# A change to a kernel

A Trainium2 kernel in raw Bass. Each change is traced through the code before it is run; then its result is given, and at the end why.

## The inputs

From the reference program:

~~~python
D_MODEL = 2048
BATCH = 1
SEQ = 256
DEPTH = 1
HEAD_DIM = 64
HEADS_PER_MIXER = 8
N_MIXERS = 4
MIX_WIDTH = N_MIXERS * HEADS_PER_MIXER * HEAD_DIM
D_FF = 4 * D_MODEL
QBLK = 128
EPS = 1e-6
NEG = -1e30
BIG = 1e30
N_BUCKETS = 32
MAX_EXACT = 16
MAX_DISTANCE = 4096
N_BIAS_HEADS = 3 * HEADS_PER_MIXER
NSA_KV_GROUPS = 2
NSA_Q_PER_GROUP = HEADS_PER_MIXER // NSA_KV_GROUPS
NSA_KV_WIDTH = NSA_KV_GROUPS * HEAD_DIM
NSA_CMP_LEN = 32
NSA_CMP_STRIDE = 16
NSA_CMP_HIDDEN = 256
NSA_SEL_LEN = 64
NSA_TOP_N = 16
NSA_WINDOW = 512
MOBA_BLOCK = 256
MOBA_TOPK = 3
LONGNET_PATTERNS = ((128, 1), (512, 4), (2048, 16))
GW = HEADS_PER_MIXER * HEAD_DIM
PROJ_SIZES = (
    GW, NSA_KV_WIDTH, NSA_KV_WIDTH, NSA_KV_WIDTH, NSA_KV_WIDTH, NSA_KV_WIDTH, NSA_KV_WIDTH, 3 * HEADS_PER_MIXER,
    GW, GW, GW,
    GW, GW, GW, HEADS_PER_MIXER,
    GW, GW, GW,
)
PROJ_WIDTH = 5920
DEPTH_2 = 2
CHUNK = 64
NEG_2 = -1e30
CONV_K = 4
HD_A = 128
W_A = D_MODEL // 2
H_A = W_A // HD_A
H_B = 4
def setup_inputs(seed=0):
    out = dict(first_inputs(seed))
    for name, value in second_inputs(seed + 1).items():
        if name != "x":
            out[name + "_2"] = value
    return out
def setup_inputs(seed=0):
    import zlib
    import numpy as np
    out = dict(_drawn_inputs(seed))
    spreads = {}
    factors = {'ev_qn_gain_2': 8.0,
     'ev_kn_gain_2': 8.0,
     'ev_rel_bias_2': 8.0,
     'od_conv_c_b_2': 6.641,
     'od_gate_b_2': 3.353,
     'od_onorm_2': 6.022}
    for name, (base, spread) in spreads.items():
        noise = np.random.default_rng([zlib.crc32(name.encode()), seed]).standard_normal(out[name].shape)
        drawn = base * np.exp(spread * noise) if base else spread * noise
        out[name] = jnp.asarray(drawn.astype(out[name].dtype))
    for name, factor in factors.items():
        out[name] = (out[name] * factor).astype(out[name].dtype)
    return out
~~~

## The kernel

This version passes the check below. Parts that the changes do not touch are left out, as marked.

~~~python
from contextlib import ExitStack
import math
import numpy as np
import concourse.bass as bass
from concourse import mybir
F32 = mybir.dt.float32
F32R = mybir.dt.float32r
BF16 = mybir.dt.bfloat16
ALU = mybir.AluOpType
ACT = mybir.ActivationFunctionType
AX = mybir.AxisListType.X
P = 128
T = 256
TT = T // P
# ... lines 15 to 18 left out
HD = 64
HEADS = 8
GRAN = 2
RAW_SLOTS = 6
# ... lines 23 to 27 left out
BIAS_W = 512
# ... lines 29 to 49 left out
    rows = np.arange(T).reshape(TT, P).T
# ... lines 51 to 70 left out
    col, batches, rows = {}, [[]], 0
# ... lines 72 to 90 left out
class Engine:
# ... lines 92 to 107 left out
    def op(self, make, after=(), signal=True, stream=False, alone=False):
        self.wait(*after)
        if self.chained and self.count and not (stream or alone):
            self.wait((self.sem, self.count))
        if not signal:
            make(self.e)
            return None
        self.count += 1
        if not stream:
            self.other = self.count
        make(self.e).then_inc(self.sem, 1)
        return (self.sem, self.count)
    def last(self):
        return (self.sem, self.count) if self.count else None
    def last_other(self):
        return (self.sem, self.other) if self.other else None
class Program:
    def __init__(self, nc, ctx, dram):
# ... lines 126 to 134 left out
        self.raw_sem = [self.semaphore(f"w_raw_landed{i}") for i in range(RAW_SLOTS)]
# ... lines 136 to 144 left out
        self.XB = (self.sbuf("xb_hi", [P, DC, T], F32R), self.sbuf("xb_lo", [P, DC, T], F32R))
        self.g_bank = [[self.psum(f"gemm{s}{t}") for t in range(TT)] for s in range(2)]
        self.g_read = [[None, None], [None, None]]
        self.bank = [self.psum(f"bank{i}") for i in range(4)]
# ... lines 149 to 152 left out
    def semaphore(self, name):
# ... lines 154 to 158 left out
    def dma(self, pairs, after=(), store=False):
# ... lines 160 to 168 left out
    def marks(self):
        return [e.last_other() for e in (self.pe, self.dve, self.act, self.pool)]
    def settle(self):
        marks = self.marks()
        yield
        yield
        for e in (self.pe, self.dve, self.act, self.pool):
            e.wait(*marks)
    def barrier(self, *more):
        marks = [*more, *[e.last_other() for e in (self.pe, self.dve, self.act, self.pool)]]
        for e in (self.pe, self.dve, self.act, self.pool):
            e.wait(*marks)
        return marks
# ... lines 182 to 188 left out
    def split_tile(self):
# ... lines 190 to 195 left out
        landed = (self.raw_sem[slot], 16 * (i // RAW_SLOTS + 1))
# ... lines 197 to 203 left out
    def gemm(self, name, x, xchunks, evacuate, room=None):
# ... lines 205 to 208 left out
        for g, (c0, w) in enumerate(groups):
            pair = self.n_group % 2
            self.n_group += 1
            banks = self.g_bank[pair]
# ... lines 213 to 264 left out
def idle(item, state):
    pass
def pipeline(items, stages, stride=2, until=None):
    state = [dict() for _ in items]
    for slot in range(stride * (len(items) - 1) + len(stages)):
        if until is not None and slot % stride == 0 and slot // stride < len(items):
            while not until(items[slot // stride]):
                yield
        for s in reversed(range(len(stages))):
            i = (slot - s) // stride
            if 0 <= i < len(items) and stride * i + s == slot:
                stages[s](items[i], state[i])
        yield
class Kernel(Program):
# ... lines 279 to 284 left out
        self.stat = self.sbuf("stat", [P, 256])
        self.spare = self.sbuf("spare", [P, T])
        self.arena = self.sbuf("arena", [P, ARENA])
        self.bank_read = [None] * 4
# ... lines 289 to 322 left out
    def c(self, name, rows=P, lo=0, hi=None):
        at, w = CONST_COLS[name]
        return self.const[0:rows, at + lo:at + (w if hi is None else hi)]
    def view(self, at, *dims, rows=P):
        n = int(np.prod(dims))
        assert at + n <= ARENA, (at, n)
        v = self.arena[0:rows, at:at + n]
        if len(dims) == 1:
            return v
        names = "abcd"[:len(dims)]
        return v.rearrange(f"p ({' '.join(names)}) -> p {' '.join(names)}", **{k: d for k, d in zip(names, dims)})
    def v(self, name, i=0, n=1):
        return self.vec[:, VEC_COL[name] + i:VEC_COL[name] + i + n]
# ... lines 336 to 338 left out
        rows = self.vector_rows()[0:n, 0, :]
# ... lines 340 to 344 left out
        bank, n = self.bank[3], DC
# ... lines 346 to 353 left out
        rows = self.vector_rows()
# ... lines 355 to 373 left out
        bank = self.bank[3]
# ... lines 375 to 391 left out
        for i, (h0, n) in enumerate(((0, 16), (16, 8))):
# ... lines 393 to 403 left out
    def to_x(self, src, n_chunks, x, chunk0, gain=None, after=(), banks=(2, 3), free=None):
        x_hi, x_lo = x
        xn = "A" if x is self.XA else "B"
        for e in (self.act, self.dve):
            e.wait(self.x_read.get(xn) if free is None else free)
        for c in range(0, n_chunks, 2):
            b = banks[(c // 2) % len(banks)]
            bank = self.bank[b]
            m = min(2, n_chunks - c)
            for j in range(m):
                for tt in range(TT):
                    t = self.pe.op(lambda e, j=j, tt=tt, c=c, bank=bank: e.transpose(
                        bank[:, (j * TT + tt) * P:(j * TT + tt + 1) * P], src(tt, c + j), self.c("ident")),
                        after=[self.bank_read[b], *after], signal=(j == m - 1 and tt == TT - 1))
            k = chunk0 + c
            if gain is None:
                hi = x_hi[:, k:k + m, :].rearrange("p a t -> p (a t)")
                lo = x_lo[:, k:k + m, :].rearrange("p a t -> p (a t)")
                r = self.act.op(lambda e, hi=hi, bank=bank, m=m: e.activation(hi, bank[:, 0:m * T], ACT.Copy), after=[t],
                                alone=True)
                d = self.dve.op(lambda e, hi=hi, lo=lo, bank=bank, m=m: e.tensor_tensor(
                    lo, bank[:, 0:m * T], hi.bitcast(F32), ALU.subtract), after=[r, t], alone=True)
            else:
                for j in range(m):
                    hi, g = x_hi[:, k + j, :], gain[:, c + j:c + j + 1]
                    piece = bank[:, j * T:(j + 1) * T]
                    r = self.act.op(lambda e, hi=hi, piece=piece, g=g: e.activation(hi, piece, ACT.Copy, scale=g),
                                    after=[t], alone=True)
                for j in range(m):
                    hi, lo, g = x_hi[:, k + j, :], x_lo[:, k + j, :], gain[:, c + j:c + j + 1]
                    piece = bank[:, j * T:(j + 1) * T]
                    d = self.dve.op(lambda e, hi=hi, lo=lo, piece=piece, g=g: e.scalar_tensor_tensor(
                        lo, piece, g, hi.bitcast(F32), ALU.mult, ALU.subtract), after=[r], alone=True)
            self.bank_read[b] = [r, d]
            for j in range(m):
                self.chunk_ready[xn, k + j] = [r, d]
            yield
    def squares(self, xs, ss, g, junk, after=()):
        for tt in range(TT):
# ... lines 443 to 445 left out
    def row_rstd(self, ss, out, after=()):
# ... lines 447 to 454 left out
    def feed(self, xs, g, gain, junk, after, free):
        run(self.to_x(lambda tt, c: xs[:, tt, g * 512 + c * P:g * 512 + (c + 1) * P], 4, self.XA, 4 * g,
                      gain=gain[:, 4 * g:4 * g + 4], after=after, banks=(0, 1, 2, 3), free=free))
        self.squares(xs, self.ss(1), g, junk, after=after)
    def lead_in(self, product, prepare, xs, gain, junk, r):
        ready = [prepare(0), prepare(1)]
        free = self.x_read.get("A", [])
# ... lines 462 to 469 left out
    def add_normed(self, y, x, grow_r):
        def prepare(g):
            cols = slice(g * 512, (g + 1) * 512)
# ... lines 473 to 476 left out
    def evac_normed(self, y, acc, grow, junk, after=()):
# ... lines 478 to 502 left out
    def behind(self, marks, evac, here=None):
        def evacuate(g, c0, w, banks, after):
            self.act.wait(*marks)
# ... lines 506 to 510 left out
    def landing(self, here):
        def landed(lo, hi):
            hit = [(min(b, hi) - max(a, lo), t) for a, b, t in here if a < hi and b > lo]
            return [t for n, t in hit] if sum(n for n, t in hit) == hi - lo else None
        return landed
    def evac_nsa(self, buf, r):
        plain = self.evac_copy(lambda tt, c0, w: buf[:, tt, c0:c0 + w], r)
        def evacuate(g, c0, w, banks, after):
# ... lines 519 to 521 left out
            for tt in range(TT):
                dst = buf[:, tt, 0:512].rearrange("p (r g d) -> p g r d", g=2, d=HD)
                src = banks[tt][:, :].rearrange("p (g r d) -> p g r d", g=2, d=HD)
                for g2 in range(2):
                    out.append(self.act.op(lambda e, g2=g2: e.activation(dst[:, g2], src[:, g2], ACT.Copy,
                                                                     scale=r[:, tt:tt + 1]),
# ... lines 528 to 530 left out
    def transposed_pairs(self, src, n, dst, scale=None, after=(), parts=P):
        for i in range(0, n, 2):
# ... lines 533 to 540 left out
            if scale is None or isinstance(scale, float):
                s = 1.0 if scale is None else scale
                r = self.act.op(lambda e, o=o, m=m, s=s: e.activation(o, self.bank[b][0:parts, 0:m * T], ACT.Copy,
                                                                      scale=s), after=[t])
# ... lines 545 to 550 left out
    def attention(self, heads, qk, bias, value, hd, finish, ready, pbuf):
# ... lines 552 to 569 left out
        def maximum(h, st):
# ... lines 571 to 573 left out
            dve.op(lambda e: e.tensor_reduce(m[:, 0:1], bank[:, 0:P], AX, ALU.max, negate=True), after=[st["s"]],
                   alone=True)
            st["mx"] = dve.op(lambda e: e.tensor_reduce(m[:, 1:2], bank[:, P:3 * P], AX, ALU.max, negate=True),
                              alone=True)
# ... lines 578 to 587 left out
        def turn(h, st):
# ... lines 589 to 594 left out
        def keep(h, st):
# ... lines 596 to 620 left out
    def block_one(self):
# ... lines 622 to 624 left out
        landed = []
        rows, got = self.load_first()
        for g in range(4):
            cols = slice(g * 512, (g + 1) * 512)
            landed.append(self.semaphore(f"x_landed{g}"))
            self.sp.e.dma_start(xin[:, :, cols], xd[:, :, cols]).then_inc(landed[g], 16)
        self.bank_read[3] = self.first_gain(rows, got)
# ... lines 632 to 641 left out
        self.barrier(self.bias_stored)
# ... lines 643 to 664 left out
        marks = self.marks()
        grow, got_g = self.gain_row("g_mix_post", 4096, marks)
        x1_here.append(self.dma([(x1[:, 1, :], xd[:, 1, :])], after=marks))
        junk = self.view(JUNK, 512)
# ... lines 669 to 674 left out
    def up(self, j):
        r = self.r(1)
        def evacuate(g, c0, w, banks, after):
# ... lines 678 to 680 left out
            out = [self.act.op(lambda e: e.activation(h[:, tt, :], banks[tt][:, :], ACT.Relu,
                                                      scale=r[:, tt:tt + 1]), alone=True,
                               after=[after, self.hid_read[b], self.r_ready]) for tt in range(TT)]
            squared = self.pool.op(lambda e: e.tensor_tensor(h, h, h, ALU.mult), after=out)
            free = self.down_done.get(j - 2, [])
            def turn(half):
                def emit():
                    run(self.to_x(lambda tt, c: h[:, tt, (2 * half + c) * P:(2 * half + c + 1) * P], 2, self.XB,
                                  8 * (j % 2) + 4 * g + 2 * half, after=[squared],
                                  banks=(half, 2 + half) if g else (2 + half, half), free=free))
# ... lines 691 to 695 left out
    def mlp(self, x, up):
# ... lines 697 to 707 left out
        junk = self.view(6144, 512)
        self.act.wait(self.pe.last_other(), self.pool.last_other())
# ... lines 710 to 760 left out
    def log_sigmoid(self, x, tmp, after=()):
# ... lines 762 to 767 left out
    def fox(self, buf, m):
# ... lines 769 to 775 left out
        for tt in range(TT):
# ... lines 777 to 781 left out
        self.bank_read[3] = r
# ... lines 783 to 789 left out
        def bias(h, i):
# ... lines 791 to 795 left out
    def sigmoid(self, out, x, after=()):
        t = self.act.op(lambda e: e.activation(out, x, ACT.Tanh, scale=0.5), after=after)
        return self.dve.op(lambda e: e.tensor_scalar(out, out, 0.5, 0.5, ALU.mult, ALU.add), after=[t])
    def nsa(self, buf, m):
# ... lines 800 to 802 left out
        gates = self.stat[:, 64:64 + TT * 24].rearrange("p (t g) -> p t g", t=TT)
# ... lines 804 to 806 left out
        rows = lambda name: dram[name][0].rearrange("(c p) n -> p c n", p=P)
# ... lines 808 to 830 left out
        yield from self.transposed_pairs(
            lambda tt, r: buf[:, tt, r * P:(r + 1) * P], 4, qT,
            scale=HD ** -0.5)
# ... lines 834 to 872 left out
        for which, x2 in enumerate(x2s):
# ... lines 874 to 923 left out
        half = nq // 2
        sbanks = [self.bank[g][:, 0:half * N_CMP].rearrange("p (q c) -> p q c", c=N_CMP) for g in range(2)]
        for tt in range(TT):
# ... lines 927 to 947 left out
        for tt in range(TT):
# ... lines 949 to 962 left out
        for tt in range(TT):
# ... lines 964 to 977 left out
        self.bank_read[2] = self.dve.last()
        self.s_free = [self.dve.last()] * 2
        self.bank_read[3] = self.dve.last()
        yield from self.mixer_out(o_sb, m)
    def turn_in_place(self, buf, col, scales, dst_bank, after=()):
        bank = self.bank[dst_bank]
# ... lines 984 to 992 left out
        self.bank_read[dst_bank] = r
        return r
    def head_rstd(self, rows, n, tmp, out, eps_scale, after=()):
# ... lines 996 to 1000 left out
    def silu_twice(self, x, tmp, after=()):
        t = self.act.op(lambda e: e.activation(tmp, x, ACT.Tanh, scale=0.5), after=[*after, self.dve.last()])
        return self.dve.op(lambda e: e.scalar_tensor_tensor(x, tmp, 1.0, x, ALU.add, ALU.mult), after=[t])
    def even_first(self, x):
        a = self.view(EV_A, TT, 4096)
        copy = self.evac_copy(lambda tt, c0, w: a[:, tt, c0:c0 + w], self.r(2))
        def evacuate(g, c0, w, banks, after):
            self.act.wait(self.x_stored, self.dve.last_other())
# ... lines 1009 to 1013 left out
    def even_layer(self, first):
# ... lines 1015 to 1037 left out
        marks = self.barrier()
        x = self.view(EV_B, TT, D)
        got = self.dma([(x, xs)], after=[*marks, self.x_stored])
        junk = self.view(EV_B + 4096, 512)
# ... lines 1042 to 1045 left out
        def evacuate(g, c0, w, banks, after):
            out = [self.dve.op(lambda e: e.tensor_tensor(x[:, tt, c0:c0 + w], banks[tt][:, 0:w], x[:, tt, c0:c0 + w],
                                                         ALU.add), after=[after, summed[g]]) for tt in range(TT)]
            def turn():
# ... lines 1050 to 1056 left out
    def rel_attention(self, a):
        tmp = self.view(U_AT2, 2048)
        st = self.stat[:, 64:96].rearrange("p (t h) -> p t h", t=TT)
        for tt in range(TT):
# ... lines 1061 to 1064 left out
            for h in (0, 8):
                v = a[:, tt, h * P:(h + 8) * P].rearrange("p (h d) -> p h d", h=8)
                normed = self.dve.op(lambda e: e.tensor_tensor(
                    v, v, st[:, tt, h:h + 8].unsqueeze(2).to_broadcast([P, 8, P]), ALU.mult))
                yield
        for tt in range(TT):
# ... lines 1071 to 1084 left out
        free = [None]
        def bias(h, i):
            return ([] if i == 2 else [(ident_bf, chunk_bf)]) + self.bias_terms(u)(h, i)
        def finish(h, o, ri):
            self.dve.op(lambda e: e.tensor_scalar(ri, ri, 0.5, None, ALU.mult), after=[free[0]])
# ... lines 1090 to 1093 left out
            run(self.to_x(lambda tt, c: o_sb[:, tt, :], 1, self.XB, h, after=[t], banks=(3,)))
            free[0] = self.pe.last()
            return t
        yield from self.attention(range(HEADS),
                                  lambda h: [[a[:, tt, c + h * P:c + (h + 1) * P] for tt in range(TT)]
                                             for c in (0, 1024)],
                                  bias, lambda h, kb: a[:, kb, 2048 + h * P:2048 + (h + 1) * P], P,
                                  finish, [r, got], PBUF2)
    def mlstm_rows(self, b, g, landed):
        dram = self.dram
        HB, DB = 4, 256
        rows = self.view(U_AT2, 5, T, rows=4)
        full = self.view(U_AT2 + 5 * T, T)
        bias = self.stat[0:4, 200:202]
        w = dram["ev_if_bias_2"]
        got = self.dma([(bias[:, k:k + 1], w[:, HB * k:HB * (k + 1)].rearrange("o h -> h o")) for k in range(2)])
# ... lines 1110 to 1114 left out
        while not landed(2048, 2056):
            yield
        self.pe.wait(landed(2048, 2056))
        bank = self.bank[3]
# ... lines 1119 to 1124 left out
        self.dve.op(lambda e: e.tensor_scalar(li, bank[0:4, 0:T], bias[:, 0:1], None, ALU.add), after=[t, got])
        r = self.dve.op(lambda e: e.tensor_scalar(lf, bank[0:4, T:2 * T], bias[:, 1:2], None, ALU.add))
        self.bank_read[3] = r
# ... lines 1128 to 1136 left out
        t = self.act.op(lambda e: e.activation(em, em, ACT.Exp, scale=-1.0), after=[t])
# ... lines 1138 to 1144 left out
        cols = self.stat[:, 64:80]
        t_cols = self.dve.op(lambda e: e.tensor_copy(cols, bank[:, 0:16]), after=[s])
        self.bank_read[3] = t_cols
        yield
    def mlstm(self, b, g):
        HB, DB = 4, 256
        full = self.view(U_AT2 + 5 * T, T)
        cols = self.stat[:, 64:80]
        ngc, emc = (cols[:, 8 * k:8 * k + 8].rearrange("p (t h) -> p t h", t=TT) for k in range(2))
# ... lines 1154 to 1164 left out
        for h in range(HB):
            dbank, sbank, obank = self.bank[0], self.bank[1], self.bank[2]
            pe.wait(prev[1])
            for i, (qb, kb) in enumerate(blocks):
                terms = ([] if i == 2 else [(ident_bf, causal_bf)]) + [
                    (self.c("ident", P, h, h + 1).to_broadcast([P, P]), full[:, kb * P:(kb + 1) * P])]
# ... lines 1171 to 1180 left out
            act.op(lambda e: e.activation(pbuf[:, 0:P], dbank[:, 0:P], ACT.Exp, bias=ngc[:, 0, h:h + 1]), after=[t])
            t = act.op(lambda e: e.activation(pbuf[:, P:3 * P], dbank[:, P:3 * P], ACT.Exp, bias=ngc[:, 1, h:h + 1]))
            yield
            den = self.stat[:, 96:98]
            for k, (lo, hi) in enumerate(((0, P), (P, 3 * P))):
                t2 = dve.op(lambda e: e.tensor_tensor_reduce(
                    out=pbuf[:, lo:hi], in0=sbank[:, lo:hi], in1=pbuf[:, lo:hi], scale=1.0, scalar=0.0,
                    op0=ALU.mult, op1=ALU.add, accum_out=den[:, k:k + 1]), after=[t, s])
            neg = self.stat[:, 98:100]
# ... lines 1190 to 1201 left out
            t = act.op(lambda e: e.activation(ptbuf, dbank[:, 0:3 * P], ACT.Copy), after=[t, prev[1]])
# ... lines 1203 to 1217 left out
            yield from self.to_x(lambda tt, c: o_sb[:, tt, c * P:(c + 1) * P], 2, self.XB, 8 + 2 * h, after=[t],
                                 banks=(3,))
    def silu_gate(self, o, z, th):
        t = self.act.op(lambda e: e.activation(th, o, ACT.Tanh, scale=0.5), after=[self.dve.last()])
        return self.dve.op(lambda e: e.scalar_tensor_tensor(z, th, 1.0, z, ALU.add, ALU.mult), after=[t])
    def odd_layer(self):
# ... lines 1224 to 1227 left out
        def evacuate(g, c0, w, banks, after):
            self.act.wait(self.x_stored, self.dve.last_other(), self.pe.last_other())
            return copy(g, c0, w, banks, after)
        run(self.gemm("od_c", self.XA, range(DC), evacuate))
        self.barrier()
        qkv = self.view(OD_Q, TT, 3072)
        zab = self.view(OD_Z, TT, 1040)
        here = []
        def evacuate(g, c0, w, banks, after):
            out = []
            for tt in range(TT):
                for lo, hi, dst, off in ((c0, min(c0 + w, 3072), qkv, 0), (max(c0, 3072), c0 + w, zab, 3072)):
                    if hi > lo:
                        out.append(self.act.op(lambda e: e.activation(
                            dst[:, tt, lo - off:hi - off], banks[tt][:, lo - c0:hi - c0], ACT.Copy,
                            scale=r[:, tt:tt + 1]), after=[after, self.r_ready]))
            here.append((c0, c0 + w, out[-1]))
            return out
        landed = self.landing(here)
        def side():
            yield from self.rg_lru(c)
            yield from self.delta_rows(qkv, zab, landed)
        xb_free = self.x_read["B"]
        interleave(self.gemm("od_d", self.XA, range(DC), evacuate), side(), OD_PACE)
        self.barrier()
        ys = self.scratch["y"].rearrange("(t p) d -> p t d", p=P)
        stage = [self.view(OD_T + i * 1024, TT, 512) for i in range(2)]
        got = [self.dma([(stage[i], xs[:, :, i * 512:(i + 1) * 512])]) for i in range(2)]
        y_stored = []
        def keep(g, c0, w, banks, after):
            s = stage[g % 2]
            r = [self.dve.op(lambda e: e.tensor_tensor(s[:, tt, :], banks[tt][:, 0:w], s[:, tt, :], ALU.add),
                             after=[after, got[g]]) for tt in range(TT)]
            y_stored.append(self.dma([(ys[:, :, c0:c0 + w], s)], after=r, store=True))
            if g + 2 < 4:
                got.append(self.dma([(s, xs[:, :, c0 + 1024:c0 + 1536])], after=[y_stored[-1]]))
            return r
# ... lines 1265 to 1272 stand in the diff
            cols = slice(g * 512, (g + 1) * 512)
            y_here.append(self.dma([(y[:, :, cols], ys[:, :, cols])], after=[*marks, y_stored[g]]))
        def finish(g, c0, w, banks, after):
            r = [self.dve.op(lambda e: e.tensor_tensor(y[:, tt, c0:c0 + w], banks[tt][:, 0:w], y[:, tt, c0:c0 + w],
                                                       ALU.add), after=[after, y_here[g]]) for tt in range(TT)]
            dst = self.out[0][:, c0:c0 + w].rearrange("(t p) d -> p t d", p=P)
            self.dma([(dst, y[:, :, c0:c0 + w])], after=r, store=True)
            return r
        run(self.gemm("od_out_b", self.XB, range(8, 16), finish))
# ... lines 1282 to 1290 stand in the diff
        return t
    def softplus(self, out, x, tmp, sign=1.0):
        self.dve.op(lambda e: e.tensor_scalar(tmp, x, -1.0, None, ALU.mult))
        self.dve.op(lambda e: e.tensor_scalar(out, x, sign, 0.0, ALU.mult, ALU.max))
        t = self.dve.op(lambda e: e.tensor_tensor(tmp, tmp, x, ALU.min))
        t = self.act.op(lambda e: e.activation(tmp, tmp, ACT.Exp), after=[t])
        t = self.act.op(lambda e: e.activation(tmp, tmp, ACT.Ln, bias=1.0))
        return self.dve.op(lambda e: e.tensor_tensor(out, out, tmp, ALU.add), after=[t])
    def rg_lru(self, c):
        NB = 8
        dve, act, pe = self.dve, self.act, self.pe
        a_all = self.view(OD_C + 4096, NB, T)
        m_all = self.view(OD_C + 6144, NB, T)
        gw = self.view(OD_C + 8192, NB, T)
        got = self.dma([(gw, self.dram["od_gate_w_2"][0].rearrange("n c d -> c n d"))],
                       after=[self.dve.last(), self.act.last(), self.pe.last()])
        sp = self.stat[:, 100:108]
        nsp, hgb, tm = self.stat[:, 108:116], self.stat[:, 116:132], self.stat[:, 132:140]
        t = self.softplus(sp, self.v("od_lambda_2", 0, NB), tm, sign=-1.0)
# ... lines 1310 to 1313 left out
        def turn(n, st):
# ... lines 1315 to 1317 left out
            for half, col in ((0, n * P), (1, 1024 + n * P)):
                for tt in range(TT):
                    st["t"] = pe.op(lambda e: e.transpose(
                        st["bank"][:, half * T + tt * P:half * T + (tt + 1) * P], c[:, tt, col:col + P],
                        self.c("ident")))
        def convolve(n, st):
            st["x"] = x = m_all[:, n, :]
            self.conv(x, st["bank"], "od_conv_c_w_2", n, NB, self.v("od_conv_c_b_2", n), after=[st["t"]])
# ... lines 1326 to 1332 stand in the diff
            for half in range(2):
                st["t"] = pe.op(lambda e: e.matmul(st["g"][:, half * T:(half + 1) * T], gw[:, n, half * P:(half + 1) * P],
                                                   st["x"], start=True, stop=True), after=[st["c"]])
        def squash(n, st):
            g, a, x = st["g"], a_all[:, n, :], st["x"]
            ig = c[:, :, n * P:(n + 1) * P]
            act.op(lambda e: e.activation(a, g[:, 0:T], ACT.Tanh, bias=hgb[:, n:n + 1], scale=0.5), after=[st["t"], ready])
            t = act.op(lambda e: e.activation(ig, g[:, T:2 * T].rearrange("p (t n) -> p t n", t=TT), ACT.Tanh,
                                              bias=hgb[:, 8 + n:9 + n], scale=0.5))
# ... lines 1342 to 1344 left out
            act.op(lambda e: e.activation(x, a, ACT.Tanh, bias=sp[:, n:n + 1], scale=sp[:, n:n + 1]), after=[t])
            st["u"] = act.op(lambda e: e.activation(a, a, ACT.Exp, bias=nsp[:, n:n + 1], scale=nsp[:, n:n + 1]))
        def ratio(n, st):
            x, tm = st["x"], self.spare[:, :]
# ... lines 1349 to 1355 stand in the diff
        yield
        for n in range(NB):
            m3 = m_all[:, n, :].rearrange("p (t n) -> p t n", t=TT)
            dve.op(lambda e: e.scalar_tensor_tensor(m3, m3, 0.5, c[:, :, n * P:(n + 1) * P], ALU.mult, ALU.mult),
# ... lines 1360 to 1363 left out
        marks = self.marks()
        act.wait(self.x_read["B"], *marks)
        for n0 in range(0, NB, 2):
            blocks = slice(n0, n0 + 2)
            th = a_all[:, blocks, :].rearrange("p n (t k) -> p n t k", t=TT)
            z = c[:, :, 1024 + n0 * P:1024 + (n0 + 2) * P].rearrange("p t (n k) -> p n t k", n=2)
            for tt in range(TT):
                t = act.op(lambda e: e.activation(th[:, :, tt], z[:, :, tt], ACT.Tanh, scale=0.5), alone=True)
            yield
            for tt in range(TT):
                dve.op(lambda e: e.scalar_tensor_tensor(th[:, :, tt], th[:, :, tt], 1.0, z[:, :, tt], ALU.add,
                                                        ALU.mult), after=[t], alone=tt > 0)
# ... lines 1376 to 1378 left out
            hi, lo = self.XB[0][:, blocks, :], self.XB[1][:, blocks, :]
            t = act.op(lambda e: e.activation(hi, m, ACT.Copy), after=[t])
            d = dve.op(lambda e: e.tensor_tensor(lo, m, hi.bitcast(F32), ALU.subtract), after=[t])
            for n in (n0, n0 + 1):
                self.chunk_ready["B", n] = [t, d]
        yield
    def square_sums(self, rows, n, junk, out, after=()):
        for h in range(n):
            t = self.act.op(lambda e: e.activation(junk, rows[:, h * P:(h + 1) * P], ACT.Square,
                                                   accum_out=out[:, h:h + 1]), after=after)
        return t
    def rstd(self, out, scale, after=()):
        t = self.dve.op(lambda e: e.tensor_scalar(out, out, scale, EPS, ALU.mult, ALU.add), after=after)
        t = self.act.op(lambda e: e.activation(out, out, ACT.Sqrt), after=[t])
        return self.dve.op(lambda e: e.reciprocal(out, out), after=[t])
    def delta_rows(self, qkv, zab, landed):
# ... lines 1395 to 1402 stand in the diff
            pe.wait(self.bank_read[b], landed(n * P, (n + 1) * P))
            for tt in range(TT):
# ... lines 1405 to 1412 stand in the diff
            b = 2 + n % 2
            pe.wait(self.bank_read[b])
# ... lines 1415 to 1420 stand in the diff
                qkv[:, :, n * P:(n + 1) * P], self.bank[b][:, 0:T].rearrange("p (t n) -> p t n", t=TT), ACT.Copy,
                scale=0.5), after=[st["t"]])
        while not landed(4096, 4112):
            yield
        for e in (pe, dve, act):
            e.wait(landed(4096, 4112))
        beta = self.stat[:, 96:112].rearrange("p (t h) -> p t h", t=TT)
        self.sigmoid(beta, zab[:, :, 1032:1040], after=[dve.last()])
        alog = self.stat[0:8, 200:201]
        dtb = self.stat[0:8, 201:202]
        got = self.dma([(alog, self.dram["od_a_log_2"].rearrange("o h -> h o")),
                        (dtb, self.dram["od_dt_bias_2"].rearrange("o h -> h o"))])
        full = self.view(OD_F, T)
        a8, t8, s8 = (self.view(OD_F + (1 + i) * T, T, rows=8) for i in range(3))
        bank = self.bank[3]
        for tt in range(TT):
            t = pe.op(lambda e: e.transpose(bank[0:8, tt * P:(tt + 1) * P], zab[:, tt, 1024:1032], ident),
                      after=[self.bank_read[3]])
        self.bank_read[3] = dve.op(lambda e: e.tensor_scalar(a8, bank[0:8, 0:T], dtb, None, ALU.add), after=[t, got])
# ... lines 1440 to 1444 left out
        for tt in range(TT):
            r = slice(tt * P, (tt + 1) * P)
# ... lines 1447 to 1455 left out
        dec = self.stat[:, 112:136]
        t = self.bank_read[3] = dve.op(lambda e: e.tensor_copy(dec, bank[:, 0:24]), after=[s])
        ndec = self.stat[:, 136:152]
        dve.op(lambda e: e.tensor_scalar(ndec, dec[:, 0:16], -1.0, None, ALU.mult))
        edec = self.stat[:, 152:176]
        t = act.op(lambda e: e.activation(edec, dec, ACT.Exp), after=[t])
        be = self.stat[:, 176:192].rearrange("p (t h) -> p t h", t=TT)
        ready = dve.op(lambda e: e.tensor_tensor(be, beta, edec[:, 0:16].rearrange("p (t h) -> p t h", t=TT), ALU.mult),
# ... lines 1464 to 1472 stand in the diff
            for tt in range(TT):
                t = self.square_sums(qkv[:, tt, 0:2048], 16, junk, st[:, tt, :])
                yield
                self.rstd(st[:, tt, :], 1.0, after=[t])
                dve.op(lambda e: e.tensor_scalar(st[:, tt, 0:8], st[:, tt, 0:8], P ** -0.5, None, ALU.mult))
                for h in (0, 8):
                    v = qkv[:, tt, h * P:(h + 8) * P].rearrange("p (h d) -> p h d", h=8)
                    yield
                    dve.op(lambda e: e.tensor_tensor(v, v, st[:, tt, h:h + 8].unsqueeze(2).to_broadcast([P, 8, P]),
                                                     ALU.mult))
        while not landed(3072, 4096):
            yield
        for e in (pe, dve, act):
            e.wait(landed(3072, 4096))
# ... lines 1487 to 1493 stand in the diff
        beta = self.stat[:, 96:112].rearrange("p (t h) -> p t h", t=TT)
        dec, ndec, edec = self.stat[:, 112:136], self.stat[:, 136:152], self.stat[:, 152:176]
        be = self.stat[:, 176:192].rearrange("p (t h) -> p t h", t=TT)
        ident_bf, causal_bf = self.masks_bf[:, 0:P], self.masks_bf[:, P:2 * P]
        Q = 4
        for h0 in range(0, HEADS, Q):
            self.barrier()
            heads = range(h0, h0 + Q)
            kT = self.view(OD_K, Q, T)
            for h in heads:
                self.turn_in_place(qkv, [h * P], [(1.0, 1.0)], 0)
                pe.wait(self.bank_read[1])
                for tt in range(TT):
                    t = pe.op(lambda e: e.transpose(self.bank[1][:, tt * P:(tt + 1) * P],
                                                    qkv[:, tt, 1024 + h * P:1024 + (h + 1) * P], ident))
# ... lines 1509 to 1514 stand in the diff
            Y = [self.view(OD_M + tt * 2560 + 1024, Q, P) for tt in range(TT)]
            B = [self.view(OD_M + tt * 2560 + 1536, Q, P) for tt in range(TT)]
            L = [self.view(OD_M + tt * 2560 + 2048, Q, P) for tt in range(TT)]
            S = [self.view(OD_S + tt * 512, Q, P) for tt in range(TT)]
            exps, a_ready, b_ready = [None, None], [None, None], [None, None]
            for tt in range(TT):
                tok = slice(tt * P, (tt + 1) * P)
                b0, b1 = self.bank[2 * tt], self.bank[2 * tt + 1]
                for i, h in enumerate(heads):
                    head = self.c("ident", P, h, h + 1).to_broadcast([P, P])
# ... lines 1525 to 1532 left out
                for i, h in enumerate(heads):
                    k = tt * 8 + h
                    act.op(lambda e: e.activation(A[tt][:, i, :], b0[:, i * P:(i + 1) * P], ACT.Exp,
                                                  bias=dec[:, k:k + 1]), after=[t])
                for i, h in enumerate(heads):
                    k = tt * 8 + h
# ... lines 1539 to 1545 stand in the diff
                for i, h in enumerate(heads):
                    ks = kT[:, i, tok]
                    pe.op(lambda e: e.matmul(b0[:, i * P:(i + 1) * P], ks, ks, start=True, stop=True), after=[exps[tt]])
                    t = pe.op(lambda e: e.matmul(b1[:, i * P:(i + 1) * P], ks, qkv[:, tt, h * P:(h + 1) * P],
                                                 start=True, stop=True))
                for i, h in enumerate(heads):
                    t_a = dve.op(lambda e: e.scalar_tensor_tensor(A[tt][:, i, :], b0[:, i * P:(i + 1) * P],
                                                            beta[:, tt, h:h + 1], A[tt][:, i, :], ALU.mult, ALU.mult),
                           after=[t], alone=i > 0)
                a_ready[tt] = self.bank_read[2 * tt] = t_a
            yield 1
            def joined(lv, tt, after):
                mask = self.c(f"level{lv}").unsqueeze(1).to_broadcast([P, Q, P])
                return self.pool.op(lambda e: e.tensor_tensor(L[tt], A[tt], mask, ALU.mult), after=after)
            hs = slice(2048 + h0 * P, 2048 + (h0 + Q) * P)
            kcol = slice(1024 + h0 * P, 1024 + (h0 + Q) * P)
            eye = ident.unsqueeze(1).to_broadcast([P, Q, P])
            first = self.c("level0").unsqueeze(1).to_broadcast([P, Q, P])
            l_ready = [joined(1, tt, [a_ready[tt]]) for tt in range(TT)]
            y_ready = [None, None]
            for tt in range(TT):
# ... lines 1567 to 1571 left out
                dve.op(lambda e: e.tensor_tensor(X[tt], eye, B[tt], ALU.subtract), after=[t2])
                y_ready[tt] = self.bank_read[2 * tt] = dve.op(lambda e: e.tensor_tensor(
                    Y[tt], eye, b0[:, :].rearrange("p (i n) -> p i n", i=Q), ALU.subtract), alone=True)
            for tt in range(TT):
# ... lines 1576 to 1582 stand in the diff
                return qkv[:, tt, sl].rearrange("p (i n) -> p i n", i=Q)
            kbe, kd = kT[:, 0:2, :], kT[:, 2:4, :]
            kbe, kd = (k.rearrange("p a (b n) -> p (a b) n", n=P) for k in (kbe, kd))
            vb = A
            for lv in range(1, N_LEVELS):
                if lv == N_LEVELS - 1:
                    operands = [self.pool.op(lambda e: e.tensor_tensor(o, rows, f, ALU.mult)) for o, rows, f in (
                        (vb[0], tokens(0, hs), col(beta, 0)), (kbe, tokens(1, kcol), col(be, 1)),
                        (kd, tokens(0, kcol), edec[:, 16 + h0:16 + h0 + Q].unsqueeze(2).to_broadcast([P, Q, P])),
                        (vb[1], tokens(1, hs), col(beta, 1)))]
                for tt in range(TT):
# ... lines 1594 to 1600 left out
                    b_ready[tt] = act.op(lambda e: e.activation(B[tt], b0[:, :].rearrange("p (i n) -> p i n", i=Q),
                                                                ACT.Copy), after=[t2])
# ... lines 1603 to 1619 left out
            self.barrier()
# ... lines 1621 to 1625 left out
            t = act.op(lambda e: e.activation(vn0, bk[0], ACT.Copy), after=[s])
            t = act.op(lambda e: e.activation(wT, bk[1], ACT.Copy, scale=-1.0))
# ... lines 1628 to 1632 left out
            t = act.op(lambda e: e.activation(state, bk[1], ACT.Copy), after=[s])
            t0 = dve.op(lambda e: e.tensor_copy(tokens(0, hs), bk[0]), after=[s])
            yield 1
            for i in range(Q):
# ... lines 1637 to 1639 left out
                s = pe.op(lambda e: e.matmul(bk[3][:, i, :], qkv[:, 1, (h0 + i) * P:(h0 + i + 1) * P], state[:, i, :],
                                             start=True, stop=True))
            vn1, oi = X[1], Y[0]
            t = act.op(lambda e: e.activation(vn1, bk[2], ACT.Copy), after=[s])
            ed1 = edec[:, 8 + h0:8 + h0 + Q].unsqueeze(2).to_broadcast([P, Q, P])
            d = dve.op(lambda e: e.tensor_tensor(oi, bk[3], ed1, ALU.mult), after=[s])
            yield 1
            for i in range(Q):
                s = pe.op(lambda e: e.matmul(bk[0][:, i, :], S[1][:, i, :], vn1[:, i, :], start=True, stop=True),
                          after=[t, t0])
            t = dve.op(lambda e: e.tensor_tensor(tokens(1, hs), bk[0], oi, ALU.add), after=[s])
# ... lines 1651 to 1679 stand in the diff
            self.sp.wait(e.last())
PROJ_A, PROJ_B = 0, 3088
OSB = 6176
U_AT = OSB + 1024
# ... lines 1684 to 1686 left out
JUNK = 6144
EV_A, EV_B = 0, 8208
# ... lines 1689 to 1691 left out
OD_Q, OD_Z = 0, 6144
OD_C = OD_Z + 2080
OD_T = OD_C
OD_F = OD_T + 2048
OD_K = OD_F + 1024
# ... lines 1697 to 1702 left out
def build(nc, dram, out, scratch, stop=99, dump=None):
    with ExitStack() as ctx:
# ... lines 1705 to 1710 left out
        k.barrier()
# ... lines 1712 to 1714 left out
IN_NAMES = ["x", "w_in", "w_out", "g_mix_pre", "g_mix_post", "g_mlp_pre", "g_mlp_post", "w_up", "w_down", "cmp_pe",
            "phik_w1", "phik_w2", "phiv_w1", "phiv_w2", "fox_bias", "rel_bias", "ev_norm_2", "ev_w_in_2",
            "ev_if_bias_2", "ev_qn_gain_2", "ev_kn_gain_2", "ev_rel_bias_2", "ev_w_out_2", "od_norm_2", "od_w_in_2",
            "od_conv_c_w_2", "od_conv_c_b_2", "od_gate_w_2", "od_gate_b_2", "od_lambda_2", "od_conv_d_w_2",
            "od_a_log_2", "od_dt_bias_2", "od_onorm_2", "od_w_out_2"]
def kernel(**inputs):
    import concourse.bacc as bacc
    from concourse.bass_utils import run_bass_kernel_spmd
# ... lines 1723 to 1732 left out
    scratch = {"x": nc.dram_tensor("x_between", (T, D), F32, kind="Internal").ap(),
               "y": nc.dram_tensor("y_between", (T, D), F32, kind="Internal").ap(),
               "bias": nc.dram_tensor("bias_by_distance", (24, BIAS_W), F32, kind="Internal").ap()}
# ... lines 1736 to 1740 left out
~~~

## The check

Each version is built for the chip and then run in the instruction-level simulator with its race detector on. The run must end, and the outputs must be finite and agree with the reference within bounds. A version can fail by a data race, a semaphore race, a deadlock, NaN or inf, wrong values, a read of memory that it has not written, or a refusal by the build. The simulator fills memory that was never written with NaN and refuses most reads of bytes that still belong to an earlier tile.

## Change 1, to the kernel above

~~~diff
--- before.py
+++ after.py
@@ -1265,8 +1265,10 @@
         y = self.view(OD_K, TT, D)
         y_here = []
         def core():
-            yield from self.delta_core(qkv, zab)
-            yield from self.delta_out(qkv, zab, xb_free)
+            normed = {}
+            yield from self.delta_core(qkv, zab, normed)
+            normed[4] = self.delta_norm(4, qkv, zab)
+            yield from self.delta_out(qkv, normed, xb_free)
         fill(core(), self.gemm("od_out_a", self.XB, range(8), keep))
         marks = [e.last_other() for e in (self.pe, self.dve, self.act)]
         for g in range(4):
@@ -1282,9 +1284,10 @@
     def conv(self, out, bank, weight, blk, n_blk, bias=None, after=()):
         tap = lambda j: self.v(weight, j * n_blk + blk)
         if bias is None:
-            t = self.act.op(lambda e: e.activation(out, bank[:, 0:T], ACT.Copy, scale=tap(3)), after=after)
+            t = self.act.op(lambda e: e.activation(out, bank[:, 0:T], ACT.Copy, scale=tap(3)), after=after, alone=True)
         else:
-            t = self.act.op(lambda e: e.activation(out, bank[:, 0:T], ACT.Identity, scale=tap(3), bias=bias), after=after)
+            t = self.act.op(lambda e: e.activation(out, bank[:, 0:T], ACT.Identity, scale=tap(3), bias=bias), after=after,
+                            alone=True)
         for s in (1, 2, 3):
             t = self.dve.op(lambda e: e.scalar_tensor_tensor(out[:, s:T], bank[:, 0:T - s], tap(3 - s), out[:, s:T],
                                                              ALU.mult, ALU.add), after=[t])
@@ -1326,7 +1329,7 @@
             st["c"] = dve.last_other()
             self.bank_read[n % 2] = act.op(lambda e: e.activation(
                 c[:, :, 1024 + n * P:1024 + (n + 1) * P],
-                st["bank"][:, T:2 * T].rearrange("p (t n) -> p t n", t=TT), ACT.Copy), after=[st["c"]])
+                st["bank"][:, T:2 * T].rearrange("p (t n) -> p t n", t=TT), ACT.Copy), after=[st["c"]], alone=True)
         def gates(n, st):
             pe.wait(self.bank_read[2 + n % 2], got)
             st["g"] = self.bank[2 + n % 2]
@@ -1349,7 +1352,7 @@
             dve.op(lambda e: e.tensor_scalar(tm, x, 1.0, None, ALU.add), after=[st["u"]])
             dve.op(lambda e: e.reciprocal(tm, tm))
             st["r"] = dve.op(lambda e: e.scalar_tensor_tensor(x, x, 2.0, tm, ALU.mult, ALU.mult))
-        yield from pipeline(range(NB), [turn, convolve, idle, gates, squash, ratio])
+        yield from pipeline(range(NB), [turn, convolve, idle, idle, gates, squash, ratio])
         for n0 in (0, 4):
             rooted = act.op(lambda e: e.activation(m_all[:, n0:n0 + 4, :], m_all[:, n0:n0 + 4, :], ACT.Sqrt),
                             after=[dve.last_other()], alone=n0 > 0)
@@ -1395,8 +1398,9 @@
         dve, act, pe = self.dve, self.act, self.pe
         ident = self.c("ident")
         NBK = 24
-        tmp2 = [self.view(OD_T + i * T, T) for i in range(2)]
-        tanh2 = [self.view(OD_T + (2 + i) * T, T) for i in range(2)]
+        tmp3 = [self.view(OD_T + i * T, T) for i in range(3)]
+        turned = [None] * 3
+        tanh2 = [self.view(OD_T + (3 + i) * T, T) for i in range(2)]
         def turn(n, st):
             b = n % 2
             st["bank"] = self.bank[b]
@@ -1405,8 +1409,9 @@
                 st["t"] = pe.op(lambda e: e.transpose(st["bank"][:, tt * P:(tt + 1) * P], qkv[:, tt, n * P:(n + 1) * P],
                                                       ident))
         def convolve(n, st):
-            st["x"] = tmp2[n % 2]
-            st["c"] = self.bank_read[n % 2] = self.conv(st["x"], st["bank"], "od_conv_d_w_2", n, NBK, after=[st["t"]])
+            st["x"] = tmp3[n % 3]
+            st["c"] = self.bank_read[n % 2] = self.conv(st["x"], st["bank"], "od_conv_d_w_2", n, NBK,
+                                                                after=[st["t"], turned[n % 3]])
         def squash(n, st):
             st["s"] = self.silu_twice(st["x"], tanh2[n % 2], after=[st["c"]])
         def back(n, st):
@@ -1415,6 +1420,7 @@
             for tt in range(TT):
                 st["t"] = pe.op(lambda e: e.transpose(self.bank[b][:, tt * P:(tt + 1) * P],
                                                       st["x"][:, tt * P:(tt + 1) * P], ident), after=[st["s"]])
+            turned[n % 3] = st["t"]
         def keep(n, st):
             b = 2 + n % 2
             self.bank_read[b] = act.op(lambda e: e.activation(
@@ -1464,9 +1470,9 @@
                        after=[t])
         yield
         st = self.stat[:, 64:96].rearrange("p (t h) -> p t h", t=TT)
-        junk = self.view(OD_T + 1024, P)
+        junk = self.view(OD_T + 1536, P)
         for n0, n1 in ((0, 16), (16, 24)):
-            for step in pipeline(range(n0, n1), [turn, convolve, squash, idle, back, keep], until=lambda n: landed(n * P, (n + 1) * P)):
+            for step in pipeline(range(n0, n1), [turn, convolve, squash, idle, idle, back, keep], until=lambda n: landed(n * P, (n + 1) * P)):
                 yield
             if n0:
                 break
@@ -1487,7 +1493,7 @@
         for tt in range(TT):
             self.silu_twice(zab[:, tt, 0:1024], self.view(OD_T, 1024), after=[dve.last()])
             yield
-    def delta_core(self, qkv, zab):
+    def delta_core(self, qkv, zab, normed):
         dve, act, pe = self.dve, self.act, self.pe
         ident = self.c("ident")
         full, nfull = self.view(OD_F, T), self.spare[:, :]
@@ -1509,6 +1515,8 @@
                 self.bank_read[1] = act.op(lambda e: e.activation(kT[:, h - h0, :], self.bank[1][:, 0:T], ACT.Copy),
                                            after=[t])
             self.barrier()
+            if h0:
+                normed[0] = self.delta_norm(0, qkv, zab)
             yield 1
             A = [self.view(OD_M + tt * 2560, Q, P) for tt in range(TT)]
             X = [self.view(OD_M + tt * 2560 + 512, Q, P) for tt in range(TT)]
@@ -1539,7 +1547,7 @@
                     g = act.op(lambda e: e.activation(S[tt][:, i, :], b1[:, i * P:(i + 1) * P], ACT.Exp,
                                                       bias=ndec[:, k:k + 1]))
                 exps[tt] = g
-            yield 1
+            yield
             for tt in range(TT):
                 tok = slice(tt * P, (tt + 1) * P)
                 b0, b1 = self.bank[2 * tt], self.bank[2 * tt + 1]
@@ -1576,7 +1584,7 @@
                 b1 = self.bank[2 * tt + 1]
                 self.bank_read[2 * tt + 1] = dve.op(lambda e: e.tensor_tensor(
                     S[tt], b1[:, :].rearrange("p (i n) -> p i n", i=Q), S[tt], ALU.mult))
-            yield 1
+            yield
             def col(x, tt):
                 return x[:, tt, h0:h0 + Q].unsqueeze(2).to_broadcast([P, Q, P])
             def tokens(tt, sl):
@@ -1651,29 +1659,32 @@
             for b in range(4):
                 self.bank_read[b] = [act.last(), dve.last()]
             yield 1
-    def delta_out(self, qkv, zab, free):
+    def delta_norm(self, h, qkv, zab):
         dve = self.dve
-        st = self.stat[:, 64:80].rearrange("p (t h) -> p t h", t=TT)
+        st = self.stat[:, 64 + 2 * h:72 + 2 * h].rearrange("p (t h) -> p t h", t=TT)
+        cols = slice(h * P, (h + 4) * P)
+        for tt in range(TT):
+            t = self.square_sums(qkv[:, tt, 2048:3072][:, cols], 4, self.view(OD_F + T, P), st[:, tt, :],
+                                 after=[dve.last_other()])
+        self.rstd(self.stat[:, 64 + 2 * h:72 + 2 * h], 1.0 / P, after=[t])
+        for tt in range(TT):
+            rows = qkv[:, tt, 2048:3072][:, cols]
+            v = rows.rearrange("p (h d) -> p h d", h=4)
+            dve.op(lambda e: e.tensor_tensor(v, v, st[:, tt, :].unsqueeze(2).to_broadcast([P, 4, P]), ALU.mult),
+                   alone=tt > 0)
+        for tt in range(TT):
+            rows = qkv[:, tt, 2048:3072][:, cols]
+            t = dve.op(lambda e: e.tensor_tensor(rows, rows, zab[:, tt, cols], ALU.mult), alone=tt > 0)
+        return t
+    def delta_out(self, qkv, normed, free):
         half = self.stat[:, 80:88]
-        marks = self.barrier()
-        for tt in range(TT):
-            t = self.square_sums(qkv[:, tt, 2048:3072], 8, self.view(OD_F, P), st[:, tt, :])
-        flat = st.rearrange("p t h -> p (t h)")
-        self.rstd(flat, 1.0 / P, after=[t])
-        dve.op(lambda e: e.tensor_scalar(half, self.v("od_onorm_2").to_broadcast([P, 8]), 0.5, None, ALU.mult))
-        yield 2
-        for h in range(0, HEADS, 4):
-            cols = slice(h * P, (h + 4) * P)
-            for tt in range(TT):
-                rows = qkv[:, tt, 2048:3072][:, cols]
-                v = rows.rearrange("p (h d) -> p h d", h=4)
-                dve.op(lambda e: e.tensor_tensor(v, v, st[:, tt, h:h + 4].unsqueeze(2).to_broadcast([P, 4, P]),
-                                                 ALU.mult))
-                t = dve.op(lambda e: e.tensor_tensor(rows, rows, zab[:, tt, cols], ALU.mult))
+        t = self.dve.op(lambda e: e.tensor_scalar(half, self.v("od_onorm_2").to_broadcast([P, 8]), 0.5, None, ALU.mult))
+        for h in (0, 4):
+            for step in self.to_x(lambda tt, c: qkv[:, tt, 2048 + (h + c) * P:2048 + (h + c + 1) * P], 4, self.XB,
+                                  8 + h, gain=half[:, h:h + 4], after=[normed[h]], banks=(0, 1, 2, 3),
+                                  free=[free, t]):
+                yield 1
             yield 1
-            for step in self.to_x(lambda tt, c: qkv[:, tt, 2048 + (h + c) * P:2048 + (h + c + 1) * P], 4, self.XB,
-                                  8 + h, gain=half[:, h:h + 4], after=[t], banks=(0, 1, 2, 3), free=free):
-                yield 1
     def finish_all(self):
         self.sp.wait(*self.stores)
         for e in (self.pe, self.dve, self.act, self.pool):
~~~

### Trace

1. Hunks in order.
   - `odd_layer`'s `core` gains a `normed` dict, runs `delta_norm(4)` after `delta_core`, and passes `normed` to `delta_out`.
   - `conv`'s first ACT op gets `alone=True`.
   - The rg_lru z copy gets `alone=True`.
   - The rg_lru pipeline gets a second idle stage.
   - `tmp2` becomes `tmp3` (OD_T+0..768), with `turned` marks. `tanh2` moves to OD_T+768..1280.
   - `junk` moves to OD_T+1536, and the delta pipeline gains an idle stage.
   - `delta_core` calls `delta_norm(0)` when h0=4. Two `yield 1` become `yield`.
   - `delta_out` is split. It loses its barrier, and its statistics sit in stat 64:72 and 72:80, with junk at OD_F+T.

2. What `alone` drops. `op` skips only `self.wait((self.sem, self.count))`. The `after` waits stay, and so does `self.count += 1`, so the mark returned is still exact. The question for each use is whether an earlier op on that same engine must be complete.

3. `conv` in rg_lru. The output is `m_all[:, n, :]`, a separate block for each n, after the barrier that precedes the side work. The input is a PSUM bank covered by `after=[st["t"]]`. No recent ACT op writes that block or the taps in `vec`. The DVE taps follow with `after=[t]` and are chained. No hazard is visible.

4. The z copy in rg_lru. It writes `c[:, :, 1024+n*P...]`, which PE transposed in `turn`. `after=[st["c"]]` is the last DVE conv op, which came after the ACT op that waited on `st["t"]`, so PE has finished. The bank mark is this ACT op alone, and the DVE reads of the bank precede it through `st["c"]`. PE's next use of the bank waits on it, so ACT and DVE also never meet on that bank.

5. The rg_lru pipeline, stride 2. `turn` is at slot 2n, `convolve` 2n+1, `gates` 2n+4, `squash` 2n+5, `ratio` 2n+6. Trip n=0 uses slots 0, 1, 4, 5, 6. For n=3, `convolve` is at 7 while `squash` of n=1 is issued first in the same slot; they touch blocks 3 and 1. Banks 0/1 are reused by `turn` n+2 at slot 2n+4, after their mark was set at 2n+1. Banks 2/3 are reused by `gates` n+2 at 2n+8, after `squash` n at 2n+5. Where that bank's mark is set is in left-out lines, but both `squash` and `ratio` precede it. `ratio` uses `spare` on DVE only, and DVE is chained. The last block, n=7, ends at slot 20 = 2*7+7-1, so the slot count covers it.

6. The delta pipeline: `turn` 2n, `convolve` 2n+1, `squash` 2n+2, `back` 2n+5, `keep` 2n+6.
   - Is `turned[n%3]` current when `convolve` n overwrites `tmp3[n%3]`? The earlier owner is n-3, whose `back` is at 2n-1, before 2n+1. For n=3: slot 5 against 7.
   - Its transpose waited on `st["s"]`, the DVE silu op, which waited on the ACT tanh that read x. One PE mark therefore covers the ACT read, the DVE write and the PE read, so the alone ACT write is ordered.
   - With only two buffers, n-2's `back` would fall at 2n+1; three buffers avoid that.
   - At n=16 (second range) the slot is 1 and the owner is n=13, whose mark persists in the closure.
   - For n=0..2 the marks are None. The old bytes at OD_T belong to `c` of rg_lru. Before that point ACT has run chained ops such as the `edec` Exp with `after=[t]`, t being a chained DVE copy, so earlier ACT and DVE uses are complete, and the PE transposes of `c` came before those.

7. `tanh2[n%2]` and banks. `silu_twice` waits `self.dve.last()`, so the tanh of n+2 follows the DVE read of n. Banks 0/1: `turn` n at 2n, mark of n-2 at 2n-3. Banks 2/3: `back` n at 2n+5, mark of `keep` n-2 at 2n+2. `junk` at 1536..1664 is clear of 0..1280 and below OD_F = OD_T+2048. The later silu of `zab` uses OD_T..+1024; `keep` made ACT wait for PE's last transposes first. Closed.

8. `delta_norm(0)` at h0=4. It reads qkv 2048..2560, last written by `t0` and `t` on DVE in the h0=0 pass; two barriers stand between. `square_sums` also waits `dve.last_other()`. Junk is OD_F+256..384, between `full` (OD_F..+256) and OD_K = OD_F+1024. The old place, OD_F, would have overwritten `full`, which the h0=4 pass still has to use. The scratch rows a8, t8, s8 lie there; their printed uses are in `delta_rows`, before these barriers. Statistics stat 64:72 are apart from 96:192, which the core keeps.

9. Alone ops in `delta_norm`. For tt=0 the scaling is chained, so it waits for `reciprocal`; tt=1 follows behind that same wait and writes other rows. In the second loop tt=0 is chained and waits for the full count, so both scalings are done; tt=1 alone reads data covered by that wait. DVE's order does not have to be assumed for a read after write, which the Trainium skill's Vector engine page warns is not safe without a semaphore. The returned mark is the last count. Of the value columns, 2048..3072, the h0=4 pass works on 2560..3072, and its query and key columns lie below 2048, so the two do not meet.

10. `delta_norm(4)` without the old barrier. Its input was written by DVE, and `after=[dve.last_other()]` covers it. `zab` was finished before the core's barriers. Junk is written by chained ACT. Stat 72:80 holds 8 values, ending where `half` (80:88) begins. The values match: each head has its own sum, scale 1/P and sqrt as before.

11. `delta_out`. `half` is written on DVE and its mark t is in `free=[free, t]`; `to_x` makes both ACT and DVE wait there, so the alone gain reads in both are covered. The transposes wait `normed[h]`, written under keys 0 and 4 before use. XB chunks 8..15 keep the old `xb_free` wait. Banks 0 and 1 use `bank_read` from the core's end. Is the nesting legal, a list inside a list if `x_read["B"]` is a list? `wait` is in left-out lines; printed uses already pass lists as items. That stays an unseen detail.

12. The removed barrier and the y load. `marks` names pe, dve, act but not pool. y covers OD_K onward, where Pool wrote `kbe` and `kd`. The `self.barrier()` after the level loop makes the other engines wait for Pool, and no Pool op is printed after it. Later marks of PE, DVE and ACT therefore carry Pool's completion.

13. Bare `yield` in `delta_core`. It changes how much of the gemm is issued between parts; `fill` is not printed. The gemm uses `g_bank`, OD_T stages and XB 0..7, disjoint from the core's data, so pacing does not alter ordering. Whether `fill` takes None is not shown.

14. Weighing. No ordering, address or value fault was found. The riskiest new access is the alone ACT write to `tmp3[n%3]`, closed by `after=[st["t"], turned[n%3]]`. What remains is unseen: `wait`'s flattening and `fill`'s treatment of None. The forecast is that it passes.

Verdict before the run: it passes the check (chance of passing: 84 in 100).

### Result

The version passed the check.

## Why change 1 passed

A near version failed with a data race:

~~~text
RaceCondition: Single-core race (core 0)
WRITE(arena) without proper synchronization with prior op READ(arena) which is PE instruction #9054, but this WRITE is only synchronized with PE instructions through #9041.
Prior Instruction I-19667 :  PE Matmult wait:S[dve_done]>=1411 out=[dt.float32@bank2_set:[[512, 128], [1, 128]]] in=[dt.float32@const_set:[[1410, 128], [1, 128]], dt.float32@arena_set+8224:[[18560, 128], [1, 128]]] start_tensor_calc=True stop_tensor_calc=True is_transpose=True tile_size=(128, 128) tile_position=(0, 0)  update:S[pe_done]++1
[cut]
~~~

From that version to this one:

~~~diff
--- before.py
+++ after.py
@@ -1399,6 +1399,7 @@
         ident = self.c("ident")
         NBK = 24
-        tmp2 = [self.view(OD_T + i * T, T) for i in range(2)]
-        tanh2 = [self.view(OD_T + (2 + i) * T, T) for i in range(2)]
+        tmp3 = [self.view(OD_T + i * T, T) for i in range(3)]
+        turned = [None] * 3
+        tanh2 = [self.view(OD_T + (3 + i) * T, T) for i in range(2)]
         def turn(n, st):
             b = n % 2
@@ -1409,6 +1410,7 @@
                                                       ident))
         def convolve(n, st):
-            st["x"] = tmp2[n % 2]
-            st["c"] = self.bank_read[n % 2] = self.conv(st["x"], st["bank"], "od_conv_d_w_2", n, NBK, after=[st["t"]])
+            st["x"] = tmp3[n % 3]
+            st["c"] = self.bank_read[n % 2] = self.conv(st["x"], st["bank"], "od_conv_d_w_2", n, NBK,
+                                                                after=[st["t"], turned[n % 3]])
         def squash(n, st):
             st["s"] = self.silu_twice(st["x"], tanh2[n % 2], after=[st["c"]])
@@ -1419,4 +1421,5 @@
                 st["t"] = pe.op(lambda e: e.transpose(self.bank[b][:, tt * P:(tt + 1) * P],
                                                       st["x"][:, tt * P:(tt + 1) * P], ident), after=[st["s"]])
+            turned[n % 3] = st["t"]
         def keep(n, st):
             b = 2 + n % 2
@@ -1468,5 +1471,5 @@
         yield
         st = self.stat[:, 64:96].rearrange("p (t h) -> p t h", t=TT)
-        junk = self.view(OD_T + 1024, P)
+        junk = self.view(OD_T + 1536, P)
         for n0, n1 in ((0, 16), (16, 24)):
             for step in pipeline(range(n0, n1), [turn, convolve, squash, idle, idle, back, keep], until=lambda n: landed(n * P, (n + 1) * P)):
~~~

The place most easily broken is the reuse of the convolution buffer. With `[turn, convolve, squash, idle, idle, back, keep]` at stride 2, `convolve` n stands at slot 2n+1 and `back` n at 2n+5. With two buffers the earlier owner is n-2, whose `back` also falls at slot 2n+1; `reversed` issues it first, but after `turn` n at slot 2n. The near version's ACT write in `conv` waits only `after=[st["t"]]`, the mark of `turn` n, so nothing orders it behind those transposes.

The message fits. The prior read is a PE transpose into bank2 from `arena_set+8224`, which is OD_T, the first buffer, and so an even n. The write is "only synchronized with PE instructions through #9041", before #9054. The message does not name the writer; it is likely `conv`'s first activation.

Here `tmp3[n % 3]` makes the owner n-3, whose `back` is at slot 2n-1, before `turn` n. The wait `after=[st["t"], turned[n % 3]]` also names that read directly. As PE matmuls complete in program order (the Trainium skill, TensorE page), the mark of `turn` n already covers it, so the third buffer alone would order it; that variant is not run. The deciding rule, that a write must be synchronized with another engine's earlier read of the same bytes, comes from the message.

On a chip. No chip run of this version is shown, and a pass in the simulator leaves that open.

The trace in hindsight. The forecast was right. Step 6 decided it: it found the clash at 2n+1 for two buffers and closed it with `turned[n%3]`; its slots 5 against 7 recount correctly, and 13 and 16 do share a buffer. Step 6 leaves out that `st["t"]` of `turn` n, issued at 2n, already follows the read at 2n-1. The pass settles, for the simulator, the doubts left open in steps 11 and 13: the nested list given to `wait`, and `fill` receiving None. Step 12 rested partly on left-out lines, since it could say only that no Pool op is printed after the barrier; step 5 likewise for the mark of banks 2/3.

To carry over. When a pipeline gains an idle stage, recompute the slot at which each rotating buffer's last reader is issued, and check that the next writer's wait reaches that reader and not only an earlier mark on the same engine.
